# A change to a kernel

A Trainium2 kernel in Tile. Each change is traced through the code before it is run; then its result is given, and at the end why.

## The inputs

From the reference program:

~~~python
D_MODEL = 1024
BATCH = 1
SEQ = 1024
DEPTH = 1
DEC_BATCH = 8
DEC_SEQ = 4
PAST_LEN = 8192
PAGE_SIZE = 128
N_META = 16
D_FF = 2816
GLA_HEADS = 4
GLA_DK = D_MODEL // (2 * GLA_HEADS)
GLA_DV = D_MODEL // GLA_HEADS
GLA_GATE_RANK = 16
GLA_GATE_TAU = 16.0
GLA_CHUNK = 64
S5_WIDTH = D_MODEL
S5_GROUP = 16
S5_GROUPS = S5_WIDTH // S5_GROUP
S5_STATE = 64
EPS = 1e-6
IN_SPLITS = (GLA_HEADS * GLA_DK, GLA_HEADS * GLA_DK, GLA_HEADS * GLA_DV, GLA_HEADS * GLA_DV,
             GLA_GATE_RANK, S5_WIDTH, D_MODEL, D_MODEL)
IN_COLS = sum(IN_SPLITS)
kernel_name = "gla_s5_gated_hybrid_step"
F32 = jnp.float32
_first_inputs = setup_inputs
_narrow_inputs = setup_inputs
~~~

The reference program's inputs, by name, type and shape:

~~~text
x_prompt: float32 [1, 1024, 1024]
x_sample: float32 [8, 4, 1024]
state_gla: float32 [1, 8, 4, 128, 256]
state_s5_re: float32 [1, 8, 64, 64]
state_s5_im: float32 [1, 8, 64, 64]
meta_tokens: float32 [16, 1024]
norm_ffn1: float32 [1, 1024]
ffn1_w_gate: float32 [1, 1024, 2816]
ffn1_w_up: float32 [1, 1024, 2816]
ffn1_w_down: float32 [1, 2816, 1024]
norm_mix: float32 [1, 1024]
w_in: float32 [1, 1024, 6160]
gla_w_gate_up: float32 [1, 16, 512]
gla_b_gate: float32 [1, 512]
gla_norm: float32 [1, 1024]
gla_w_out: float32 [1, 1024, 1024]
s5_a_re: float32 [1, 64, 64]
s5_a_im: float32 [1, 64, 64]
s5_log_dt: float32 [1, 64]
s5_b_re: float32 [1, 64, 64, 16]
s5_b_im: float32 [1, 64, 64, 16]
s5_c_re: float32 [1, 64, 16, 64]
s5_c_im: float32 [1, 64, 16, 64]
s5_d: float32 [1, 64, 16]
s5_w_glu_a: float32 [1, 1024, 1024]
s5_w_glu_b: float32 [1, 1024, 1024]
w_out: float32 [1, 1024, 1024]
norm_ffn2: float32 [1, 1024]
ffn2_w_gate: float32 [1, 1024, 2816]
ffn2_w_up: float32 [1, 1024, 2816]
ffn2_w_down: float32 [1, 2816, 1024]
norm_final: float32 [1024]
~~~

## The kernel

This version passes the check below. Parts that the changes do not touch are left out, as marked.

~~~python
from contextlib import ExitStack
import numpy as np
import concourse.bass as bass
from concourse import mybir
from concourse.masks import make_identity
P = 128
FT, FR, I32 = mybir.dt.float32, mybir.dt.float32r, mybir.dt.int32
AF, OP = mybir.ActivationFunctionType, mybir.AluOpType
EPS = 1e-6
GATE_TAU = 16.0
QSCALE = 128 ** -0.5
MAGIC = 12582912.0
TWO_PI_HI = 6.28125
TWO_PI_LO = 0.0019353071795864769
class Ops:
    def __init__(self, nc):
        self.nc = nc
    def tt(self, out, a, b, op, eng=None):
        (eng or self.nc.vector).tensor_tensor(out=out, in0=a, in1=b, op=op)
    def mul(self, out, a, b, eng=None):
        self.tt(out, a, b, OP.mult, eng)
    def add(self, out, a, b, eng=None):
        self.tt(out, a, b, OP.add, eng)
    def sub(self, out, a, b, eng=None):
        self.tt(out, a, b, OP.subtract, eng)
    def ts(self, out, a, s1, op0, s2=None, op1=None, eng=None):
        kw = {} if op1 is None else dict(op1=op1)
        (eng or self.nc.vector).tensor_scalar(out=out, in0=a, scalar1=s1, scalar2=s2, op0=op0, **kw)
    def stt(self, out, a, s, b, op0, op1):
        self.nc.vector.scalar_tensor_tensor(out=out, in0=a, scalar=s, in1=b, op0=op0, op1=op1)
    def cmul(self, ore, oim, ar, ai, br, bi, t1, t2, engs=None):
        e1, e2 = engs or (None, None)
        self.mul(t1, ar, br, e1)
        self.mul(t2, ai, bi, e2)
        self.mul(ore, ar, bi, e1)
        self.mul(oim, ai, br, e2)
        self.add(oim, ore, oim, e2)
        self.sub(ore, t1, t2, e1)
# ... lines 39 to 69 left out
    k, th, q, wr, wi, t1, t2 = (T(n) for n in ("yk", "th", "q", "wr", "wi", "u1", "u2"))
# ... lines 71 to 89 left out
    for _ in range(3):
# ... lines 91 to 114 left out
def s5_powers(o, apr, api, L, br):
    (t1, t2) = L
    n = 1
    while n < 8:
        h = min(n, 8 - n)
        o.cmul(apr[:, n + 1:n + 1 + h], api[:, n + 1:n + 1 + h],
               apr[:, 1:1 + h], api[:, 1:1 + h],
               br(apr[:, n:n + 1], h), br(api[:, n:n + 1], h), t1[:, :h], t2[:, :h])
        n += h
        yield
class S5:
    NT = 146
    def __init__(self, ctx, tc, nc, A, ps_sm, par, ident, dram):
        self.tc, self.nc, self.A, self.ps_sm = tc, nc, A, ps_sm
        self.par, self.ident, self.dram = par, ident, dram
        self.o = Ops(nc)
        self.bp = ctx.enter_context(tc.tile_pool(name="s5base", bufs=1))
        b = self.bp
        self.apr = b.tile([P, 9, 32], FT, name="apr")
        self.api = b.tile([P, 9, 32], FT, name="api")
        self.cf = [b.tile([P, 32], FT, name=f"cf{i}") for i in range(2)]
        self.r8 = b.tile([P, 32], FT, name="r8")
        self.wp = [b.tile([P, 8, 32], FT, name=f"wp{i}") for i in range(2)]
        self.delta = b.tile([P, 16], FT, name="delta")
        self.pg = b.tile([64, 129], FT, name="pg")
        nc.sync.dma_start(self.pg, A["par2"])
        self.Ad = [dram.tile([8, 64, 64], FT, name=f"Ad{i}") for i in range(2)]
        self.kd = [dram.tile([P, 8, 16], FT, name=f"kd{i}") for i in range(8)]
        self.ub = [dram.tile([P, 8, self.NT], FT, name=f"ub{i}") for i in range(8)]
        self.yb = [dram.tile([P, 8, 138], FT, name=f"yb{i}") for i in range(8)]
    def base(self):
# ... lines 146 to 151 left out
        with self.tc.tile_pool(name="s5t", bufs=1) as tp:
            T = lambda n: tp.tile([P, 32], FT, name="a" + n)
# ... lines 154 to 156 left out
            nc.vector.tensor_copy(self.api[:, 1], d["Ei"])
            nc.gpsimd.memset(self.apr[:, 0], 1.0)
            nc.gpsimd.memset(self.api[:, 0], 0.0)
            nc.vector.tensor_copy(self.cf[0], d["cr"])
            nc.vector.tensor_copy(self.cf[1], d["ci"])
            L = [tp.tile([P, 4, 32], FT, name=f"L{i}") for i in range(2)]
            yield from s5_powers(o, self.apr, self.api, L, lambda a, h: a.to_broadcast([P, h, 32]))
            yield
            o.ts(self.r8, d["er"], 1.0, OP.add)
# ... lines 166 to 170 left out
            nc.vector.tensor_copy(w[1], d["wi"])
            src = w
            for i in range(-3, 8):
                dst = w if i < 0 else [self.wp[0][:, i], self.wp[1][:, i]]
                if i < 0 or i > 0:
                    o.mul(t1, src[0], src[0])
# ... lines 177 to 184 left out
                    o.mul(dst[1], dst[1], t1)
                else:
                    nc.vector.tensor_copy(dst[0], src[0])
                    nc.vector.tensor_copy(dst[1], src[1])
                src = dst
                yield
        with self.tc.tile_pool(name="s5t2", bufs=1) as tp:
            pg = self.pg
            def T2(n):
                one = n in ("dt",) or (n[0] == "d" and n != "den")
                return tp.tile([64, 1 if one else 64], FT, name="b" + n)
            d = yield from s5_base(o, nc, T2, pg[:, 0:64], pg[:, 64:128], pg[:, 128:129], [64, 64])
            pr = [tp.tile([64, 9, 64], FT, name=f"pr{i}") for i in range(2)]
            o.ts(pr[0][:, 1], d["Er"], 1.0, OP.add)
            nc.vector.tensor_copy(pr[1][:, 1], d["Ei"])
            L = [tp.tile([64, 4, 64], FT, name=f"LL{i}") for i in range(2)]
            yield from s5_powers(o, pr[0], pr[1], L, lambda a, h: a.to_broadcast([64, h, 64]))
            yield
            cp = [tp.tile([64, 8, 64], FT, name=f"cp{i}") for i in range(2)]
            crb, cib = (d[n][:, None, :].to_broadcast([64, 4, 64]) for n in ("cr", "ci"))
            nc.vector.tensor_copy(cp[0][:, 0], d["cr"])
            nc.vector.tensor_copy(cp[1][:, 0], d["ci"])
            for l in (1, 4):
                r = slice(l, l + 4)
                o.cmul(cp[0][:, r], cp[1][:, r], pr[0][:, r], pr[1][:, r], crb, cib, L[0], L[1])
                yield
            for i in range(2):
                for l in range(8):
                    nc.sync.dma_start(self.Ad[i][7 - l], cp[i][:, l])
            yield
    def open_pools(self, ctx, pool):
        self.tp = pool(ctx, "s5tab", bufs=2)
        self.wk = b = pool(ctx, "s5wk")
        nc, A = self.nc, self.A
        self.h0 = b.tile([P, 64, 8], FT, name="h0")
        self.xs = [b.tile([P, 32, 8], FT, name=f"xs{i}") for i in range(2)]
        self.fin = b.tile([P, 64], FT, name="fin")
        self.blk = [b.tile([P, 4, 32], FT, name=f"blk{i}") for i in range(2)]
        nc.sync.dma_start(self.h0, A["s5h0"])
        for t in self.blk:
            nc.gpsimd.memset(t, 0.0)
        self.u_done = set()
        self.toep = [self.wk.tile([P, 8, P], FT, name=f"toep{i}") for i in range(2)]
        for t in self.toep:
            nc.gpsimd.memset(t, 0.0)
        self.ust = [self.wk.tile([P, 8, self.NT], FT, name=n, bufs=2 if n == "U" else 1) for n in ("U", "ust")]
        for t in self.ust:
            nc.gpsimd.memset(t[:, 4:8, 0:8], 0.0)
            nc.gpsimd.memset(t[:, 0:4, 138:146], 0.0)
    def put_u(self, k, t0, n, ps, last):
        nc = self.nc
        st = self.ust[min(k, 1)]
        npr = min(1024, t0 + n) - t0
        c0 = 10 + t0 // 8
        nc.scalar.activation(out=st[:, :, c0:c0 + npr // 8],
                             in_=ps[:, 0:npr].rearrange("p (n s) -> p s n", s=8), func=AF.Copy)
        if last:
            smp = ps[:, npr:npr + 32].rearrange("p (n s) -> p s n", s=4)
            nc.scalar.activation(out=st[:, 0:4, 0:8], in_=smp, func=AF.Copy)
            nc.scalar.activation(out=st[:, 4:8, 138:146], in_=smp, func=AF.Copy)
            nc.scalar.activation(out=st[:, :, 8:10],
                                 in_=ps[:, npr + 32:npr + 48].rearrange("p (n s) -> p s n", s=8), func=AF.Copy)
            nc.scalar.dma_start(self.ub[k], st)
            self.u_done.add(k)
    def tables(self, k):
        nc, o, A, tp = self.nc, self.o, self.A, self.tp
        js = slice(4 * k, 4 * k + 4)
        v, g = nc.vector, nc.gpsimd
        at = [tp.tile([P, 512], FT, name=f"at{i}", bufs=1) for i in range(2)]
        bt = [tp.tile([P, 512], FT, name=f"bt{i}", bufs=1) for i in range(2)]
        for i in range(2):
            nc.sync.dma_start(at[i], self.Ad[i][:, 8 * k:8 * k + 8, :].rearrange("s g p -> s (g p)")[:, None, :]
                              .to_broadcast([8, 16, 512]))
            nc.sync.dma_start(bt[i], A[("s5bT_re", "s5bT_im")[i]][:, 512 * k:512 * k + 512][None, :, :]
                              .to_broadcast([8, 16, 512]))
        cb = [tp.tile([P, 4, 16], FT, name=f"cb{i}", bufs=1) for i in range(4)]
        for t, n in zip(cb, ("s5c_re", "s5c_im", "s5b_re", "s5b_im")):
            nc.sync.dma_start(t, A[n][:, js])
        yield
        ca = [tp.tile([P, 4, 9, 16], FT, name=f"ca{i}", bufs=1) for i in range(2)]
        t = [tp.tile([P, 4, 9, 16], FT, name=f"ct{i}", bufs=1) for i in range(2)]
# ... lines 266 to 275 left out
        u = [tp.tile([P, 4, 16], FT, name=f"bu{i}", bufs=1) for i in range(4)]
# ... lines 277 to 292 left out
        cx = tp.tile([P, 8, P], FT, name="cx")
# ... lines 294 to 300 left out
        kl = tp.tile([P, 8, 16], FT, name="kl", bufs=1)
# ... lines 302 to 304 left out
        rot = [tp.tile([P, 4, 130], FT, name=f"rot{i}") for i in range(2)]
        nc.gpsimd.memset(rot[0][:, :, 0:1], 1.0)
        nc.gpsimd.memset(rot[1][:, :, 0:1], 0.0)
        q = [tp.tile([P, 4, 9, 16], FT, name=f"ct{i}", bufs=1).rearrange("p a b c -> p (a b c)")[:, :256]
             .rearrange("p (j n) -> p j n", j=4) for i in range(2)]
# ... lines 310 to 322 left out
        bx = tp.tile([P, 8, 2, 64], FT, name="bx", bufs=1)
        bv = [bx[:, :, i, :] for i in range(2)]
        V = lambda a: a.rearrange("p (g q) -> p g q", q=64)
        for i in range(2):
            x = [tp.tile([P, 4, 9, 16], FT, name=f"ct{c}", bufs=1).rearrange("p a b c -> p (a b c)")[:, :512] for c in range(2)]
            o.mul(x[0], at[0], bt[i])
            o.mul(x[1], at[1], bt[1 - i], g)
            (o.sub, o.add)[i](bv[i], V(x[0]), V(x[1]))
            if i == 0:
                yield
        self.tab = getattr(self, "tab", {})
        self.tab[k] = (cx, bx, toep, rot)
    def loadu(self, k):
        assert k in self.u_done
        U = self.wk.tile([P, 8, self.NT], FT, name="U", bufs=2)
        ubv = self.ub[k].rearrange("(g c) s n -> s c g n", c=16)
        for s in range(8):
            self.nc.sync.dma_start(U[16 * s:16 * s + 16], ubv[s])
        self.U = getattr(self, "U", {})
        self.U[k] = U
    def states(self, k):
        nc, o, wk = self.nc, self.o, self.wk
        js = slice(4 * k, 4 * k + 4)
        v, g = nc.vector, nc.gpsimd
        cx, bx, toep, rot = self.tab.pop(k)
        U = self.U.pop(k)
        X = [wk.tile([P, 4, 138], FT, name=f"X{i}") for i in range(2)]
        d0 = wk.tile([P, 4, 130], FT, name="d0")
        nc.gpsimd.tensor_copy(d0, self.r8[:, js, None].to_broadcast([P, 4, 130]))
        nc.gpsimd.memset(d0[:, :, 0:1], 0.0)
        for b in range(4):
            px = self.ps_sm()
            for h in range(2):
                nc.tensor.matmul(px[:, h * 138:h * 138 + 138], bx[:, 2 * b + h].rearrange("p i q -> p (i q)"),
                                 U[:, 2 * b + h, 8:146], start=True, stop=True)
            for h in range(2):
                for i in range(2):
                    dst, src = X[i][64 * h:64 * h + 64, b], px[64 * i:64 * i + 64, h * 138:h * 138 + 138]
                    if h == 0 or i == 0:
                        nc.scalar.activation(out=dst, in_=src, func=AF.Copy)
                    else:
                        v.tensor_copy(dst, src)
        yield
        xr, xi = X[0][:, :, 0:130], X[1][:, :, 0:130]
        for i in range(2):
            g.tensor_copy(self.xs[i][:, js], X[i][:, :, 130:138])
        t = [wk.tile([P, 4, 130], FT, name=f"st{i}") for i in range(4)]
        o.mul(t[1], rot[1], xi, g)
        o.mul(t[0], rot[0], xr)
        o.mul(t[3], rot[1], xr, g)
        o.mul(t[2], rot[0], xi)
        yield
        G, S = (t[0], t[2]), (t[1], t[3])
        o.add(G[0], t[0], t[1])
        o.sub(G[1], t[2], t[3])
        F = lambda a: a.rearrange("p j n -> p (j n)")
        for i in range(2):
            v.tensor_tensor_scan(F(S[i]), F(d0), F(G[i]), 0.0, OP.mult, OP.add)
        yield
        HT = wk.tile([P, 8, 139], FT, name="HT", bufs=2)
        g.tensor_copy(HT[:, :, 0:8], self.h0[:, 8 * k:8 * k + 8])
        g.memset(HT[:, :, 8:9], 0.0)
        z = (xr, t[0], xi, t[2])
        o.mul(z[1], rot[1], S[1], g)
        o.mul(z[0], rot[0], S[0])
        o.mul(z[3], rot[0], S[1], g)
        o.mul(z[2], rot[1], S[0])
        HV = HT.rearrange("p (j h) n -> p h j n", h=2)
        yield
        for h in range(2):
            r = slice(64 * h, 64 * h + 64)
            o.sub(HV[0:64, h, :, 9:139], z[0][r], z[1][r])
            o.add(HV[64:128, h, :, 9:139], z[2][r], z[3][r])
        g.tensor_copy(self.fin[:, 8 * k:8 * k + 8, None], HT[:, :, 138:139])
        self.out_args = (toep, cx, HT, U)
    def outputs(self, k, dst):
        nc, wk = self.nc, self.wk
        v = nc.vector
        toep, cx, HT, U = self.out_args
        yield
        ysb = wk.tile([P, 8, 138], FT, name="ysb")
        for b in range(4):
            py = self.ps_sm()
            for h in range(2):
                q = 2 * b + h
                nc.tensor.matmul(py[:, h * 138:h * 138 + 138], toep[:, q], U[:, q, 0:138], start=True, stop=False)
                nc.tensor.matmul(py[:, h * 138:h * 138 + 138], cx[:, q], HT[:, q, 0:138], start=False, stop=True)
            nc.scalar.activation(out=ysb[:, 2 * b:2 * b + 2].rearrange("p g n -> p (g n)"), in_=py[:, :276], func=AF.Copy)
            if b == 1:
                yield
        ybv = self.yb[k].rearrange("(g c) t n -> t c g n", c=16)
        for s in range(8):
            nc.sync.dma_start(ybv[s], ysb[16 * s:16 * s + 16])
        yield
        yield
        yt = wk.tile([P, 8, 138], FT, name="ysb")
        nc.sync.dma_start(yt, self.yb[k])
        yield
        yield
        y5 = wk.tile([P, NT2], FT, name="y5")
        nc.scalar.activation(out=y5[:, 0:1024].rearrange("p (n s) -> p s n", s=8), in_=yt[:, :, 10:138], func=AF.Gelu_apprx_tanh)
        nc.scalar.activation(out=y5[:, 1024:1056].rearrange("p (n s) -> p s n", s=4), in_=yt[:, 0:4, 0:8], func=AF.Gelu_apprx_tanh)
        nc.scalar.dma_start(dst, y5)
    def finish(self):
        nc, o = self.nc, self.o
        nc.sync.dma_start(self.A["o_s5fin"], self.fin)
        q = [self.wk.tile([P, 4, w], FT, name=n).rearrange("p j n -> p (j n)")[:, :256].rearrange("p (j b) -> p j b", b=8)
             for n, w in (("st0", 130), ("st1", 130), ("st2", 130), ("st3", 130), ("X0", 138), ("X1", 138))]
        nc.sync.dma_start(q[4], self.A["s5h0p_re"])
        nc.sync.dma_start(q[5], self.A["s5h0p_im"])
        ar, ai = (x[:, 4, :, None].to_broadcast([P, 32, 8]) for x in (self.apr, self.api))
        o.cmul(q[0], q[1], ar, ai, q[4], q[5], q[2], q[3])
        for i in range(2):
            o.add(q[i], q[i], self.xs[i])
            nc.sync.dma_start(self.A["o_s5smp"][i], q[i])
CH3 = [(0, 256), (256, 384), (640, 432)]
CH2 = [(0, 256), (256, 384), (640, 416)]
NMAX = 432
NT3, NT2 = 1072, 1056
FGROUPS = [[4 * i + j for j in range(4)] for i in range(5)] + [[20, 21]]
class Weights:
    AHEAD_SPLIT, AHEAD_LOAD = 2, 4
    def __init__(self, ctx, tc, nc, src, order):
        self.nc, self.src, self.order = nc, src, order
        self.rp = ctx.enter_context(tc.tile_pool(name="wraw", bufs=2))
        self.hp = ctx.enter_context(tc.tile_pool(name="wspl", bufs=3))
        self.nl = self.ns = 0
        self.raw, self.hl = {}, {}
    def load_to(self, n):
        while self.nl <= min(n, len(self.order) - 1):
            t = self.rp.tile([P, 1024], FT, name="wr")
            self.nc.sync.dma_start(t, self.src[self.order[self.nl]])
            self.raw[self.nl] = t
            self.nl += 1
    def split_to(self, n):
        while self.ns <= min(n, len(self.order) - 1):
            self.load_to(self.ns)
            r = self.raw.pop(self.ns)
            h = self.hp.tile([P, 1024], FR, name="wh")
            l = self.hp.tile([P, 1024], FR, name="wl")
            self.nc.scalar.activation(out=h, in_=r, func=AF.Copy)
            self.nc.vector.tensor_tensor(out=l, in0=r, in1=h.bitcast(FT), op=OP.subtract)
            self.hl[self.ns] = (h, l)
            self.ns += 1
    def get(self, i, oldest=None):
        first = i if oldest is None else oldest
        self.split_to(i)
        self.split_to(first + self.AHEAD_SPLIT)
        self.load_to(first + self.AHEAD_LOAD)
        for k in [k for k in self.hl if k < first]:
            del self.hl[k]
        return self.hl[i]
def build(ctx, tc, nc, A):
    o = Ops(nc)
    v, g, act, pe = nc.vector, nc.gpsimd, nc.scalar, nc.tensor
    E = ctx.enter_context
    def pool(ctx_, name, bufs=1, side="left"):
        return ctx_.enter_context(tc.tile_pool(name=name, bufs=bufs, side=side, reuse_waits="tile"))
    cs = pool(ctx, "const")
    dram = E(tc.tile_pool(name="scratch", bufs=1, space=bass.MemoryType.DRAM))
    ps = E(tc.tile_pool(name="psum", bufs=4, space=bass.MemoryType.PSUM))
    def ps_mm():
        return ps.tile([P, 512], FT, name="mm")
    def ps_sm():
        return ps.tile([P, 512], FT, name="sm")
    par = cs.tile([P, 148], FT, name="par")
    ident = cs.tile([P, P], FT, name="ident")
    eps = cs.tile([P, 1], FT, name="eps")
    one1 = cs.tile([P, 1], FT, name="one1")
# ... lines 492 to 494 left out
    W = Weights(ctx, tc, nc, A["wst"], A["order"])
    xa = pool(ctx, "acts")
    class Sched:
        def __init__(self):
            self.gens, self.n, self.q = [], 0, []
        def later(self, d, fn):
            self.q.append((self.n + d, fn))
        def slot(self):
            self.n += 1
            due = [f for (t, f) in self.q if t <= self.n]
            self.q = [(t, f) for (t, f) in self.q if t > self.n]
            for f in due:
                f()
            for gen in list(self.gens):
                if next(gen, "end") == "end":
                    self.gens.remove(gen)
        def flush(self):
            while self.q:
                self.slot()
        def drain(self, *gens):
            while any(x in self.gens for x in gens) if gens else self.gens:
                self.slot()
        def add(self, gen, wait=0):
            if wait:
                self.later(wait, lambda: self.gens.append(gen))
            else:
                self.gens.append(gen)
            return gen
    sch = Sched()
    def new_x(ch):
        return [tuple(xa.tile([P, 8, n], FR, name=f"x{i}{c}") for i in "hl") for c, (t0, n) in enumerate(ch)]
    def split(xh, xl, t, eng=None):
        act.activation(out=xh, in_=t, func=AF.Copy)
        (eng or v).tensor_tensor(out=xl, in0=t, in1=xh.bitcast(FT), op=OP.subtract)
    def group(ws, x, n, off=0, nk=8):
        p = ps_mm()[:, :n]
        wh, wl = ws
        for k in range(nk):
            b = slice(P * (off + k), P * (off + k + 1))
            xh, xl = x[k]
            pe.matmul(p, wh[:, b], xh, start=(k == 0), stop=False)
            pe.matmul(p, wh[:, b], xl, start=False, stop=False)
            pe.matmul(p, wl[:, b], xh, start=False, stop=(k == nk - 1))
        return p
    def xk(x, c):
        return [(x[c][0][:, k], x[c][1][:, k]) for k in range(8)]
    def tiles(jobs, ch, x, head=False, pair=False):
        jobs = list(jobs)
        seq = []
        cs_ = range(len(ch))
        if head:
            a, b = jobs[:2]
            seq += [(j, c, a[0]) for j in (a, b) for c in cs_[:-1]]
            seq += [(a, cs_[-1], a[0]), (b, cs_[-1], None)]
            jobs = jobs[2:]
        if pair:
            for a, b in zip(jobs[::2], jobs[1::2]):
                seq += [(j, c, a[0]) for c in cs_ for j in (a, b)]
        else:
            seq += [(j, c, None) for j in jobs for c in cs_]
        for (i, ev), c, old in seq:
            p = group(W.get(i, old), xk(x(c), c), ch[c][1])
            ev(c, ch[c][0], ch[c][1], p)
            sch.slot()
    def rsqrt(tp, src, n, scale, rows=P):
        x, y, t = (tp.tile([P, 4], FT, name=f"rq{i}", bufs=2)[:rows, :n] for i in range(3))
        s = tp.tile([P, 4], I32, name="rqs", bufs=2)[:rows, :n]
# ... lines 562 to 565 left out
        for _ in range(3):
            if n == 1:
                o.ts(t, y, y, OP.mult, x, OP.mult)
                o.ts(y, t, 1.5, OP.add, y, OP.mult)
            else:
                o.mul(t, y, y)
                o.mul(t, t, x)
                o.stt(y, t, 1.5, y, OP.add, OP.mult)
        return y
    class Norm:
        def __init__(self, tp, ch, h, gcol, out=None):
            self.tp, self.ch, self.h, self.gcol, self.out = tp, ch, h, gcol, out
            self.acc, self.x = {}, {}
            self.done = set()
        def add(self, c, m):
            n = self.ch[c][1]
            if c not in self.acc:
                self.acc[c] = self.tp.tile([P, NMAX], FT, name="nacc", bufs=2)[:, :n]
                act.activation(out=self.acc[c], in_=self.h[c][:, m], func=AF.Square)
            else:
                q = self.tp.tile([P, NMAX], FT, name="nsq", bufs=2)[:, :n]
                act.activation(out=q, in_=self.h[c][:, m], func=AF.Square)
                o.add(self.acc[c], self.acc[c], q)
        def sums(self, c):
            n = self.ch[c][1]
            self.cuts = [min(j, n - P) for j in range(0, n, P)]
            p = ps_sm()
            for j, q in enumerate(self.cuts):
                pe.matmul(p[:, j:j + 1], self.acc[c][:, q:q + P], one1, start=True, stop=True)
            self.rs = rsqrt(self.tp, p[:, 0:len(self.cuts)], len(self.cuts), 1.0 / 1024)
        def apply(self, c):
            t0, n = self.ch[c]
            r = ps_sm()[:, :n]
            for j, q in enumerate(self.cuts):
                pe.matmul(r[:, q:q + P], self.rs[:, j:j + 1].to_broadcast([P, P]), ident, start=True, stop=True)
            if self.out is None:
                self.x[c] = tuple(xa.tile([P, 8, n], FR, name=f"x{i}{c}") for i in "hl")
            for k in range(8):
                t = self.tp.tile([P, NMAX], FT, name="at", bufs=2)[:, :n]
                o.stt(t, self.h[c][:, k], par[:, self.gcol + k:self.gcol + k + 1], r, OP.mult, OP.mult)
                if self.out is None:
                    split(self.x[c][0][:, k], self.x[c][1][:, k], t, eng=g if k % 2 else v)
                else:
                    nc.sync.dma_start(self.out[:, k, t0:t0 + n], t)
            self.done.add(c)
        def fin(self, c, d=None):
            if d is None:
                self.sums(c)
                self.apply(c)
            else:
                sch.later(d, lambda: self.sums(c))
                sch.later(d + 1, lambda: self.apply(c))
        def get(self, c):
            while c not in self.done:
                sch.slot()
            return self.x
    def ffn(i, ch, h, xget, tp, nxt, corder):
        cs_ = range(len(ch))
        for gi, fs in enumerate(FGROUPS):
            kf = len(fs)
            nm = 8 // kf
            ah, al, sg = {}, {}, {}
            def ev_gate(c, t0, n, p, f):
                sg[c, f] = tp.tile([P, NMAX], FT, name="sg", bufs=4)
                act.activation(out=sg[c, f][:, :n], in_=p, func=AF.Silu)
            def ev_up(c, t0, n, p, f):
                t = tp.tile([P, NMAX], FT, name="at", bufs=2)[:, :n]
                o.mul(t, p, sg.pop((c, f))[:, :n])
                ah[c, f] = tp.tile([P, n], FR, name=f"ah{c}{f % 4}")
                al[c, f] = tp.tile([P, n], FR, name=f"al{c}{f % 4}")
                split(ah[c, f], al[c, f], t)
            jobs = []
            for f in fs:
                jobs.append((i, lambda c, t0, n, p, f=f: ev_gate(c, t0, n, p, f)))
                jobs.append((i + 1, lambda c, t0, n, p, f=f: ev_up(c, t0, n, p, f)))
                i += 2
            tiles(jobs, ch, xget, head=gi == 0)
            last = gi == len(FGROUPS) - 1
            def down(c, m):
                n = ch[c][1]
                p = group(W.get(i + m // nm, i if last else None), [(ah[c, f], al[c, f]) for f in fs], n,
                          off=(m % nm) * kf, nk=kf)
                o.stt(h[c][:, m], p, 0.5, h[c][:, m], OP.mult, OP.add)
            if not last:
                for m in range(8):
                    for c in cs_:
                        down(c, m)
                        sch.slot()
            else:
                for c in corder:
                    for m in range(8):
                        down(c, m)
                        nxt.add(c, m)
                        sch.slot()
                    nxt.fin(c, 3)
            i += 8 // nm
        return i
    hsp = dram.tile([P, 8, NT2], FT, name="h_spill")
    s5ctx = ctx.enter_context(ExitStack())
    c1 = ExitStack()
    hp = pool(c1, "h1", side="right")
    tp = pool(c1, "f1", side="right")
    h = [hp.tile([P, 8, n], FT, name=f"h{c}") for c, (t0, n) in enumerate(CH3)]
    for q in range(4):
        nc.sync.dma_start(h[0][:, 2 * q:2 * q + 2], A["xT"][:, 2 * q:2 * q + 2, 0:CH3[0][1]])
    nc.sync.dma_start(par, A["par"])
    W.load_to(0)
    for q in range(2):
        nc.sync.dma_start(h[1][:, 4 * q:4 * q + 4], A["xT"][:, 4 * q:4 * q + 4, CH3[1][0]:CH3[2][0]])
    W.load_to(1)
    for q in range(2):
        nc.sync.dma_start(h[2][:, 4 * q:4 * q + 4], A["xT"][:, 4 * q:4 * q + 4, CH3[2][0]:])
    n1 = Norm(tp, CH3, h, 0)
    for c in range(3):
        for m in range(8):
            n1.add(c, m)
        if c == 0:
            W.split_to(0)
            n1.fin(c)
        else:
            if c == 1:
                W.split_to(1)
            n1.fin(c, 2 * c - 1)
    s5 = S5(s5ctx, tc, nc, A, ps_sm, par, ident, dram)
    sch.add(s5.base(), wait=12)
    n2 = Norm(tp, CH3, h, 8)
    wi = ffn(0, CH3, h, n1.get, tp, n2, (0, 1, 2))
    sch.drain()
    while 2 not in n2.done:
        sch.slot()
    for c, (t0, n) in enumerate(CH2):
        nc.sync.dma_start(hsp[:, :, t0:t0 + n], h[c][:, :, :n])
    c1.close()
    ga = dram.tile([8, P, NT2], FT, name="gate_a")
    gb = dram.tile([8, P, NT2], FT, name="gate_b")
    y5d = dram.tile([8, P, NT2], FT, name="y5")
    c1 = ExitStack()
    tp = pool(c1, "p2")
    s5.open_pools(c1, pool)
    def s5_chain():
        for _ in s5.tables(0):
            yield
        for k in range(8):
            s5.loadu(k)
            yield
            gens = [s5.states(k)] + ([s5.tables(k + 1)] if k < 7 else [])
            while gens:
                for x in list(gens):
                    if next(x, "end") == "end":
                        gens.remove(x)
                if gens:
                    yield
            sch.add(s5.outputs(k, y5d[k]))
    sch.add(s5_chain())
    tiles([(wi + k, lambda c, t0, n, p, k=k: s5.put_u(k, t0, n, p, c == 2)) for k in range(8)], CH3, n2.get, head=True)
    wi += 8
    def ev_gate(c, t0, n, p, dst, m):
        t = tp.tile([P, NMAX], FT, name="gt", bufs=2)[:, :n]
        act.activation(out=t, in_=p, func=AF.Sigmoid)
        nc.scalar.dma_start(dst[m, :, t0:t0 + n], t)
    x2 = [n2.x[c] for c in range(3)]
    xg = [(a[:, :, :n], b[:, :, :n]) for (a, b), (t0, n) in zip(x2, CH2)]
    tiles([(wi + 8 * q + m, lambda c, t0, n, p, d=d, m=m: ev_gate(c, t0, n, p, d, m))
           for q, d in enumerate((gb, ga)) for m in range(8)], CH2, lambda c: xg)
    wi += 16
    sch.drain()
    s5.finish()
    c1.close()
    s5ctx.close()
    ogd = dram.tile([8, P, NT2], FT, name="og")
    tpool = pool(ctx, "tmp")
    tmp = lambda name: tpool.tile([P, NMAX], FT, name=name, bufs=2)
    cg = ExitStack()
    gp = pool(cg, "glr", side="right")
    glr = gp.tile([P, NT3], FT, name="glr")
    gup = gp.tile([P, 512], FT, name="gup")
    with ExitStack() as c1:
        tp = pool(c1, "glw", side="right")
        for q in range(8):
            nc.sync.dma_start(gup[16 * q:16 * q + 16], A["gate_up"])
        glw = tp.tile([P, 8, 16], FT, name="glw")
        nc.sync.dma_start(glw, A["w_glr"])
        gl2 = tp.tile([P, 8, P], FR, name="gl2")
# ... lines 749 to 751 left out
        o.sub(wv[:, :, :, 1], src, wv[:, :, :, 0].bitcast(FT))
        for c, (t0, n) in enumerate(CH3):
            p = ps_mm()[:, :n]
            for k in range(8):
                pe.matmul(p, gl2[:, k], x2[c][0][:, k], start=(k == 0), stop=False)
                pe.matmul(p, gl2[:, k], x2[c][1][:, k], start=False, stop=(k == 7))
            act.activation(out=glr[:, t0:t0 + n], in_=p, func=AF.Copy)
            sch.slot()
    tp = pool(cg, "gla", side="right")
    t_ = lambda sh, name, dt=FT, bufs=1: tp.tile(sh, dt, name=name, bufs=bufs)
    cm = t_([P, P], "cmask", I32)
# ... lines 763 to 784 left out
    PT = [t_([P, P], f"PT{i}") for i in range(2)]
# ... lines 786 to 791 left out
    def blocks(t):
        return (t[:, 0:1024].rearrange("p (i t) -> p i t", t=P), t[:, 1024:1056].rearrange("p (i t) -> p i t", t=4))
    def prep(hd, D):
        B = t_([P, NT3], "B")
        G = t_([P, NT3], "G")
# ... lines 797 to 799 left out
        pp = []
        for c, (t0, n) in enumerate(CH3):
            r = slice(32 * c, 32 * c + 32)
            pp.append(ps_sm()[:, :n])
            pe.matmul(pp[c], gup[r, P * hd:P * hd + P], glr[r, t0:t0 + n], start=True, stop=True)
        for c, (t0, n) in enumerate(CH3):
            act.activation(out=B[:, t0:t0 + n], in_=pp[c], func=AF.Abs, bias=bg)
            o.ts(G[:, t0:t0 + n], pp[c], bg, OP.add, 0.0, OP.min)
# ... lines 808 to 823 left out
        G = t_([P, NT3], "G")
# ... lines 825 to 831 left out
        G = t_([P, NT3], "G")
# ... lines 833 to 839 left out
    def win(i):
        t = P * i if i < 8 else NT3 - P
        c = max(c for c in range(3) if CH3[c][0] <= t)
        return c, t - CH3[c][0], t
    def gla(hd, D):
        qc, kc, qi, kd = D["E"]
# ... lines 846 to 849 left out
        def A_(i):
            c, q, t = win(i)
            r = slice(t, t + P)
            p = ps_sm()
            pe.matmul(p[:, 0:P], kc[:, r], qc[:, r], start=True, stop=True)
            pe.transpose(p[:, P:2 * P], kd[:, r], ident)
            if i < 8:
                pt = PT[i % 2]
                v.copy_predicated(pt, cm, p[:, 0:P])
            else:
                pt = PTs
                v.copy_predicated(pt, sm, p[:, 80:112])
            kt = t_([P, P], "kt", bufs=2) if i < 8 else t_([P, P], "kt8")
            act.activation(out=kt, in_=p[:, P:2 * P], func=AF.Copy)
            st["pt", i], st["kt", i] = pt, kt
        def norm_rows(p, rows):
            sq = t_([P, 256], "sq")
            ss = t_([P, 1], "ss", bufs=2)
            act.activation(out=sq[:rows], in_=p, func=AF.Square, accum_out=ss[:rows])
            rs = rsqrt(tp, ss[:rows], 1, 1.0 / 256, rows)
            on = t_([P, 256], "on", bufs=2)
            act.activation(out=on[:rows], in_=p, func=AF.Copy, scale=rs)
            return on
        def B_(i):
            c, q, t = win(i)
            p = ps_sm()
            S = st["S"]
# ... lines 877 to 886 left out
        def C_(i):
            on = st.pop(("on", i))
            n = P if i < 8 else 32
            t = P * i
            sr = D["sr"]
            p = ps_sm()
            for e in range(2):
                pe.transpose(p[:, e * n:e * n + n], on[:n, P * e:P * e + P], ident[:n, :n])
            f = t_([P, 2, P], "ogf", bufs=2)[:, :, :n]
            for e in range(2):
                o.stt(f[:, e], p[:, e * n:e * n + n], par[:, 16 + 2 * hd + e:17 + 2 * hd + e], sr[:, e, t:t + n], OP.mult, OP.mult)
            nc.sync.dma_start(ogd[2 * hd:2 * hd + 2, :, t:t + n].rearrange("e p t -> p e t"), f)
# ... lines 899 to 907 left out
        S = t_([P, 256], "S", bufs=2)
# ... lines 909 to 946 left out
    def window(hd, wi, prev):
        D = {}
# ... lines 949 to 969 left out
        def ev_k(c, t0, n, p):
            for e in (kc, kd):
                o.mul(e[:, t0:t0 + n], p, e[:, t0:t0 + n])
        def ev_q(c, t0, n, p):
            for e in (qc, qi):
                o.stt(e[:, t0:t0 + n], p, QSCALE, e[:, t0:t0 + n], OP.mult, OP.mult)
        tiles([(wi + 2, ev_k), (wi + 3, ev_q)], CH3, lambda c: x2)
        if prev is not None:
            sch.drain(prev)
        sr = t_([P, 2, NT2], "sr")
        D["sr"] = sr
        gen = sch.add(gla(hd, D), wait=2)
        def ev_r(c, t0, n, p, e):
            t = tmp("ta")[:, :n]
            act.activation(out=t, in_=p, func=AF.Sigmoid)
            o.mul(sr[:, e, t0:t0 + n], p, t)
        tiles([(wi + 4 + e, lambda c, t0, n, p, e=e: ev_r(c, t0, n, p, e)) for e in range(2)], CH2, lambda c: xg,
              pair=hd == 3)
        return wi + 6, gen
    gen = None
    for hd in range(4):
        wi, gen = window(hd, wi, gen)
    s5d = dram.tile([8, P, NT2], FT, name="s5o")
    y5 = new_x(CH2)
    q = 0
    for c, (t0, n) in enumerate(CH2):
        m = 1024 // n
        for k0 in range(0, 8, m):
            s = t_([P, NT3], f"E{q % 4 + 1}a")[:, :m * n].rearrange("p (k t) -> p k t", t=n)
            q += 1
            nc.sync.dma_start(s, y5d[k0:k0 + m, :, t0:t0 + n].rearrange("k p t -> p k t"))
            for k in range(m):
                split(y5[c][0][:, k0 + k], y5[c][1][:, k0 + k], s[:, k])
    sgb, zb = {}, {}
    seq = [(m, c) for m in range(8) for c in range(3)]
    def load_z(j):
        if j < len(seq):
            m, c = seq[j]
            t0, n = CH2[c]
            zb[m, c] = tmp("tb")[:, :n]
            nc.sync.dma_start(zb[m, c], gb[m, :, t0:t0 + n])
    def ev_b(c, t0, n, p, m):
        t = tmp("ta")[:, :n]
        act.activation(out=t, in_=p, func=AF.Sigmoid)
        o.mul(t, t, zb.pop((m, c)))
        load_z(3 * m + c + 2)
        sgb[m, c] = t
    def ev_a(c, t0, n, p, m):
        t = sgb.pop((m, c))
        o.mul(t, p, t)
        nc.sync.dma_start(s5d[m, :, t0:t0 + n], t)
    def glu(ms):
        tiles([(wi + 2 * m + e, lambda c, t0, n, p, m=m, ev=ev: ev(c, t0, n, p, m))
               for m in ms for e, ev in enumerate((ev_b, ev_a))], CH2, lambda c: y5, pair=True)
    load_z(0)
    load_z(1)
    glu(range(3))
    sch.drain()
    cg.close()
    ch2 = ExitStack()
    h2 = pool(ch2, "h2", side="right")
    h = [h2.tile([P, 8, CH2[c][1]], FT, name=f"g{c}") for c in range(2)]
    cm_ = ExitStack()
    mp = pool(cm_, "mrg", side="right")
    og = [tuple(mp.tile([P, 8, n], FR, name=f"o{i}{c}") for i in "hl") for c, (t0, n) in enumerate(CH2)]
    def load_og():
        st = []
        for c, (t0, n) in enumerate(CH2):
            for k0 in range(0, 8, 2):
                s = mp.tile([P, 2, NMAX], FT, name="ogs", bufs=3)[:, :, :n]
                nc.sync.dma_start(s, ogd[k0:k0 + 2, :, t0:t0 + n].rearrange("k p t -> p k t"))
                st.append((c, k0, s))
                if len(st) > 2:
                    c_, k_, s_ = st.pop(0)
                    for k in range(2):
# ... lines 1045 to 1050 left out
        for c in range(2):
            t0, n = CH2[c]
            nc.sync.dma_start(h[c], hsp[:, :, t0:t0 + n])
            yield
    sch.add(load_og())
    glu(range(3, 8))
    wi += 16
    sch.drain()
    mg = new_x(CH2)
    ld = {}
    def load_m(j):
        if j < len(seq):
            m, c = seq[j]
            t0, n = CH2[c]
            a, b = tmp("ta")[:, :n], tmp("tb")[:, :n]
            nc.sync.dma_start(a, ga[m, :, t0:t0 + n])
            nc.sync.dma_start(b, s5d[m, :, t0:t0 + n])
            ld[m, c] = (a, b)
    def ev_m(c, t0, n, p, m):
        a, b = ld.pop((m, c))
        t = mp.tile([P, NMAX], FT, name="mt", bufs=2)[:, :n]
        o.mul(t, p, a)
        o.add(t, t, b)
        load_m(3 * m + c + 2)
        split(mg[c][0][:, m], mg[c][1][:, m], t)
    load_m(0)
    load_m(1)
    tiles([(wi + m, lambda c, t0, n, p, m=m: ev_m(c, t0, n, p, m)) for m in range(8)], CH2, lambda c: og)
    wi += 8
    cm_.close()
    tp = pool(ch2, "f2", side="right")
    h.append(tp.tile([P, 8, CH2[2][1]], FT, name="g2"))
    nc.sync.dma_start(h[2], hsp[:, :, CH2[2][0]:])
    n3 = Norm(tp, CH2, h, 24)
    def w_out(m, c, j):
        p = group(W.get(j), xk(mg, c), CH2[c][1])
        o.add(h[c][:, m], p, h[c][:, m])
        n3.add(c, m)
        sch.slot()
    for m in range(8):
        for c in range(2):
            w_out(m, c, wi + m)
    n3.fin(0, 1)
    n3.fin(1, 3)
    for m in range(8):
        w_out(m, 2, wi + 8 + m)
    n3.fin(2, 3)
    wi += 16
    n4 = Norm(tp, CH2, h, 32, out=A["o_y"])
    wi = ffn(wi, CH2, h, n3.get, tp, n4, (2, 1, 0))
    sch.flush()
    assert wi == len(A["order"])
    ch2.close()
def _pair(x):
    r = x.shape[2:]
    y = x.reshape((32, 2, 64) + r).transpose((1, 2, 0) + tuple(range(3, 3 + len(r))))
    return np.ascontiguousarray(y.reshape((128, 32) + r))
def _mtiles(w):
    n = w.shape[1] // P
    return w.reshape(8, P, n, P).transpose(2, 1, 0, 3).reshape(n, P, 1024)
def _ffn_tiles(wg, wu, wd):
    g, u = _mtiles(wg), _mtiles(wu)
    d = wd.reshape(22, P, 8, P)
    out = []
    for fs in FGROUPS:
        for f in fs:
            out += [g[f], u[f]]
        nm = 8 // len(fs)
        for m in range(0, 8, nm):
            out.append(d[fs[0]:fs[-1] + 1, :, m:m + nm].transpose(1, 2, 0, 3).reshape(P, 1024))
    return out
def _arrays(x):
    x = {k: np.asarray(v) for k, v in x.items()}
    one = {k: v[0] for k, v in x.items()}
    w_in = one["w_in"]
    q, k, v, r, gl, u, ga, gb = np.split(w_in, np.cumsum([512, 512, 1024, 1024, 16, 1024, 1024]), axis=1)
    t = _ffn_tiles(one["ffn1_w_gate"], one["ffn1_w_up"], one["ffn1_w_down"])
    t += list(_mtiles(u)) + list(_mtiles(gb)) + list(_mtiles(ga))
    vt = v.reshape(2, 4, P, 4, 256).transpose(3, 0, 2, 1, 4).reshape(4, 2, P, 1024)
    kt, qt, rt = _mtiles(k), _mtiles(q), _mtiles(r)
    for h in range(4):
        t += [vt[h, 0], vt[h, 1], kt[h], qt[h], rt[2 * h], rt[2 * h + 1]]
    at, bt = _mtiles(one["s5_w_glu_a"]), _mtiles(one["s5_w_glu_b"])
    for m in range(8):
        t += [bt[m], at[m]]
    t += list(_mtiles(one["gla_w_out"])) + list(_mtiles(one["w_out"]))
    n_o = len(t)
    t += _ffn_tiles(one["ffn2_w_gate"], one["ffn2_w_up"], one["ffn2_w_down"])
    order = list(range(n_o)) + list(range(n_o - 8, n_o)) + list(range(n_o, len(t)))
    tok = np.concatenate([x["x_prompt"][0], x["x_sample"].reshape(32, 1024), x["meta_tokens"]], 0)
    fm = lambda a: a.reshape(8, P).T
    par = np.concatenate([
        fm(one["norm_ffn1"]), fm(one["norm_mix"]), fm(one["gla_norm"]), fm(one["norm_ffn2"]), fm(x["norm_final"]),
        one["gla_b_gate"].reshape(4, P).T, fm(one["s5_d"].reshape(-1)),
        _pair(one["s5_a_re"]), _pair(one["s5_a_im"]), _pair(np.repeat(one["s5_log_dt"][:, None], 64, 1))], 1)
    sr, si = one["state_s5_re"], one["state_s5_im"]
    arrays = dict(
        wst=np.stack(t), xT=tok.T.reshape(8, P, NT3).transpose(1, 0, 2), par=par,
# ... lines 1149 to 1156 left out
        s5h0p_re=_pair(sr.transpose(1, 2, 0)), s5h0p_im=_pair(si.transpose(1, 2, 0)))
    return {k: np.ascontiguousarray(a) for k, a in arrays.items()}, order
_OUTS = dict(o_y=(P, 8, NT2), o_s5fin=(P, 64), o_s5smp=(2, P, 32, 8), o_glap=(4, P, 256), o_glas=(4, P, 8, 256))
def _results(o):
    y = o["o_y"].transpose(2, 1, 0).reshape(NT2, 1024)
    f = o["o_s5fin"]
    s = o["o_s5smp"].reshape(2, 2, 64, 32, 8).transpose(0, 4, 3, 1, 2).reshape(2, 1, 8, 64, 64)
    return (y[None, :1024], y[1024:].reshape(8, 4, 1024), o["o_glap"][None, None],
            f[:64].T[None, None], f[64:].T[None, None],
            o["o_glas"].transpose(2, 0, 1, 3)[None], s[0], s[1])
def kernel(**inputs):
# ... lines 1168 to 1170 left out
    nc = _bacc.Bacc("TRN2", target_bir_lowering=False, num_devices=1)
    ins, order = _arrays(inputs)
    arrays, A = {}, {"order": order}
    for name, a in ins.items():
        arrays[name] = a
        A[name] = nc.dram_tensor(name, a.shape, mybir.dt.from_np(a.dtype), kind="ExternalInput").ap()
    for name, shape in _OUTS.items():
        A[name] = nc.dram_tensor(name, shape, FT, kind="ExternalOutput").ap()
    with _tile.TileContext(nc) as tc, ExitStack() as ctx:
        ctx.enter_context(tc.manual_schedule())
        build(ctx, tc, nc, A)
    r = _run(nc, [arrays], core_ids=[0])
    return tuple(np.ascontiguousarray(a) for a in _results(r.results[0]))
~~~

## The check

Each version is built for the chip and then run in the instruction-level simulator with its race detector on. The run must end, and the outputs must be finite and agree with the reference within bounds. A version can fail by a data race, a semaphore race, a deadlock, NaN or inf, wrong values, a read of memory that it has not written, or a refusal by the build. The simulator fills memory that was never written with NaN and refuses most reads of bytes that still belong to an earlier tile. Tile gives a tile its slot at its first write; tiles of one tag take their slots in the order in which the code first writes them, while other ready work may be reordered; a deadlock over slots is found when the kernel is built. The race detector takes semaphore waits and drains, with what follows from them, as order. Queue order serves between TensorE's matmuls and transposes, except in the row-tile case below; on another engine it does not order a compute instruction's write after an earlier compute instruction's read, whatever the distance. It also counts as data races, when nothing orders them, two engines on one PSUM bank and 32-partition quadrant, reads included; two matmuls from different row tiles of one tiling mode into one bank and quadrant; and two Pool instructions in which different Q7 cores both read or both write the same 16 partitions, the cores being counted from each operand's start partition. A wait on an engine's compute instruction covers its earlier compute instructions. Most reads of SBUF or PSUM bytes last written under another tensor's name are refused, padding included.

## Change 1, to the kernel above

~~~diff
--- before.py
+++ after.py
@@ -212,6 +212,13 @@
                 for l in range(8):
                     nc.sync.dma_start(self.Ad[i][7 - l], cp[i][:, l])
             yield
+    def open_u(self, ctx, pool):
+        self.up = pool(ctx, "s5u")
+        self.u_done = set()
+        self.ust = [self.up.tile([P, 8, self.NT], FT, name=n, bufs=2 if n == "U" else 1) for n in ("U", "ust")]
+        for t in self.ust:
+            self.nc.gpsimd.memset(t[:, 4:8, 0:8], 0.0)
+            self.nc.gpsimd.memset(t[:, 0:4, 138:146], 0.0)
     def open_pools(self, ctx, pool):
         self.tp = pool(ctx, "s5tab", bufs=2)
         self.wk = b = pool(ctx, "s5wk")
@@ -223,14 +230,9 @@
         nc.sync.dma_start(self.h0, A["s5h0"])
         for t in self.blk:
             nc.gpsimd.memset(t, 0.0)
-        self.u_done = set()
         self.toep = [self.wk.tile([P, 8, P], FT, name=f"toep{i}") for i in range(2)]
         for t in self.toep:
             nc.gpsimd.memset(t, 0.0)
-        self.ust = [self.wk.tile([P, 8, self.NT], FT, name=n, bufs=2 if n == "U" else 1) for n in ("U", "ust")]
-        for t in self.ust:
-            nc.gpsimd.memset(t[:, 4:8, 0:8], 0.0)
-            nc.gpsimd.memset(t[:, 0:4, 138:146], 0.0)
     def put_u(self, k, t0, n, ps, last):
         nc = self.nc
         st = self.ust[min(k, 1)]
@@ -334,7 +336,7 @@
         self.tab[k] = (cx, bx, toep, rot)
     def loadu(self, k):
         assert k in self.u_done
-        U = self.wk.tile([P, 8, self.NT], FT, name="U", bufs=2)
+        U = self.up.tile([P, 8, self.NT], FT, name="U", bufs=2)
         ubv = self.ub[k].rearrange("(g c) s n -> s c g n", c=16)
         for s in range(8):
             self.nc.sync.dma_start(U[16 * s:16 * s + 16], ubv[s])
@@ -439,7 +441,7 @@
 CH2 = [(0, 256), (256, 384), (640, 416)]
 NMAX = 432
 NT3, NT2 = 1072, 1056
-FGROUPS = [[4 * i + j for j in range(4)] for i in range(5)] + [[20, 21]]
+FGROUPS = [[0, 1]] + [[4 * i + j + 2 for j in range(4)] for i in range(5)]
 class Weights:
     AHEAD_SPLIT, AHEAD_LOAD = 2, 4
     def __init__(self, ctx, tc, nc, src, order):
@@ -575,7 +577,7 @@
     class Norm:
         def __init__(self, tp, ch, h, gcol, out=None):
             self.tp, self.ch, self.h, self.gcol, self.out = tp, ch, h, gcol, out
-            self.acc, self.x = {}, {}
+            self.acc, self.x, self.pend = {}, {}, None
             self.done = set()
         def add(self, c, m):
             n = self.ch[c][1]
@@ -583,10 +585,16 @@
                 self.acc[c] = self.tp.tile([P, NMAX], FT, name="nacc", bufs=2)[:, :n]
                 act.activation(out=self.acc[c], in_=self.h[c][:, m], func=AF.Square)
             else:
+                self.lag()
                 q = self.tp.tile([P, NMAX], FT, name="nsq", bufs=2)[:, :n]
                 act.activation(out=q, in_=self.h[c][:, m], func=AF.Square)
-                o.add(self.acc[c], self.acc[c], q)
+                self.pend = (self.acc[c], q)
+        def lag(self):
+            if self.pend is not None:
+                o.add(self.pend[0], self.pend[0], self.pend[1])
+                self.pend = None
         def sums(self, c):
+            self.lag()
             n = self.ch[c][1]
             self.cuts = [min(j, n - P) for j in range(0, n, P)]
             p = ps_sm()
@@ -601,7 +609,7 @@
             if self.out is None:
                 self.x[c] = tuple(xa.tile([P, 8, n], FR, name=f"x{i}{c}") for i in "hl")
             for k in range(8):
-                t = self.tp.tile([P, NMAX], FT, name="at", bufs=2)[:, :n]
+                t = self.tp.tile([P, NMAX], FT, name="at", bufs=3)[:, :n]
                 o.stt(t, self.h[c][:, k], par[:, self.gcol + k:self.gcol + k + 1], r, OP.mult, OP.mult)
                 if self.out is None:
                     split(self.x[c][0][:, k], self.x[c][1][:, k], t, eng=g if k % 2 else v)
@@ -629,10 +637,10 @@
                 sg[c, f] = tp.tile([P, NMAX], FT, name="sg", bufs=4)
                 act.activation(out=sg[c, f][:, :n], in_=p, func=AF.Silu)
             def ev_up(c, t0, n, p, f):
-                t = tp.tile([P, NMAX], FT, name="at", bufs=2)[:, :n]
+                t = tp.tile([P, NMAX], FT, name="at", bufs=3)[:, :n]
                 o.mul(t, p, sg.pop((c, f))[:, :n])
-                ah[c, f] = tp.tile([P, n], FR, name=f"ah{c}{f % 4}")
-                al[c, f] = tp.tile([P, n], FR, name=f"al{c}{f % 4}")
+                ah[c, f] = tp.tile([P, n], FR, name=f"ah{c}{fs.index(f)}")
+                al[c, f] = tp.tile([P, n], FR, name=f"al{c}{fs.index(f)}")
                 split(ah[c, f], al[c, f], t)
             jobs = []
             for f in fs:
@@ -641,23 +649,30 @@
                 i += 2
             tiles(jobs, ch, xget, head=gi == 0)
             last = gi == len(FGROUPS) - 1
-            def down(c, m):
+            def down(c, m, i):
                 n = ch[c][1]
-                p = group(W.get(i + m // nm, i if last else None), [(ah[c, f], al[c, f]) for f in fs], n,
+                p = group(W.get(i + m // nm), [(ah[c, f], al[c, f]) for f in fs], n,
                           off=(m % nm) * kf, nk=kf)
                 o.stt(h[c][:, m], p, 0.5, h[c][:, m], OP.mult, OP.add)
             if not last:
                 for m in range(8):
                     for c in cs_:
-                        down(c, m)
+                        down(c, m, i)
                         sch.slot()
             else:
-                for c in corder:
-                    for m in range(8):
-                        down(c, m)
+                for m in range(8):
+                    for c in corder[:2]:
+                        down(c, m, i)
                         nxt.add(c, m)
                         sch.slot()
-                    nxt.fin(c, 3)
+                i += 8 // nm
+                for c, d in zip(corder, (1, 3)):
+                    nxt.fin(c, d)
+                for m in range(8):
+                    down(corder[2], m, i)
+                    nxt.add(corder[2], m)
+                    sch.slot()
+                nxt.fin(corder[2], 2)
             i += 8 // nm
         return i
     hsp = dram.tile([P, 8, NT2], FT, name="h_spill")
@@ -690,11 +705,11 @@
     sch.add(s5.base(), wait=12)
     n2 = Norm(tp, CH3, h, 8)
     wi = ffn(0, CH3, h, n1.get, tp, n2, (0, 1, 2))
-    sch.drain()
-    while 2 not in n2.done:
-        sch.slot()
+    s5.open_u(s5ctx, pool)
     for c, (t0, n) in enumerate(CH2):
         nc.sync.dma_start(hsp[:, :, t0:t0 + n], h[c][:, :, :n])
+    u_jobs = [(wi + k, lambda c, t0, n, p, k=k: s5.put_u(k, t0, n, p, c == 2)) for k in range(8)]
+    tiles(u_jobs[:2], CH3, n2.get, head=True)
     c1.close()
     ga = dram.tile([8, P, NT2], FT, name="gate_a")
     gb = dram.tile([8, P, NT2], FT, name="gate_b")
@@ -703,21 +718,28 @@
     tp = pool(c1, "p2")
     s5.open_pools(c1, pool)
     def s5_chain():
-        for _ in s5.tables(0):
+        for _, _y in enumerate(s5.tables(0)):
             yield
+            if _ == 4:
+                s5.loadu(0)
+        prev = None
         for k in range(8):
-            s5.loadu(k)
-            yield
             gens = [s5.states(k)] + ([s5.tables(k + 1)] if k < 7 else [])
+            n = 0
             while gens:
                 for x in list(gens):
                     if next(x, "end") == "end":
                         gens.remove(x)
+                n += 1
+                if n == 4 and k < 7:
+                    s5.loadu(k + 1)
                 if gens:
                     yield
-            sch.add(s5.outputs(k, y5d[k]))
+            while prev in sch.gens:
+                yield
+            prev = sch.add(s5.outputs(k, y5d[k]))
     sch.add(s5_chain())
-    tiles([(wi + k, lambda c, t0, n, p, k=k: s5.put_u(k, t0, n, p, c == 2)) for k in range(8)], CH3, n2.get, head=True)
+    tiles(u_jobs[2:], CH3, n2.get)
     wi += 8
     def ev_gate(c, t0, n, p, dst, m):
         t = tp.tile([P, NMAX], FT, name="gt", bufs=2)[:, :n]
@@ -1125,6 +1147,7 @@
     w_in = one["w_in"]
     q, k, v, r, gl, u, ga, gb = np.split(w_in, np.cumsum([512, 512, 1024, 1024, 16, 1024, 1024]), axis=1)
     t = _ffn_tiles(one["ffn1_w_gate"], one["ffn1_w_up"], one["ffn1_w_down"])
+    n1 = len(t)
     t += list(_mtiles(u)) + list(_mtiles(gb)) + list(_mtiles(ga))
     vt = v.reshape(2, 4, P, 4, 256).transpose(3, 0, 2, 1, 4).reshape(4, 2, P, 1024)
     kt, qt, rt = _mtiles(k), _mtiles(q), _mtiles(r)
@@ -1136,7 +1159,9 @@
     t += list(_mtiles(one["gla_w_out"])) + list(_mtiles(one["w_out"]))
     n_o = len(t)
     t += _ffn_tiles(one["ffn2_w_gate"], one["ffn2_w_up"], one["ffn2_w_down"])
-    order = list(range(n_o)) + list(range(n_o - 8, n_o)) + list(range(n_o, len(t)))
+    n_f = n_o + n1
+    order = (list(range(n1)) + list(range(n1 - 4, n_o)) + list(range(n_o - 8, n_o))
+             + list(range(n_o, n_f)) + list(range(n_f - 4, n_f)))
     tok = np.concatenate([x["x_prompt"][0], x["x_sample"].reshape(32, 1024), x["meta_tokens"]], 0)
     fm = lambda a: a.reshape(8, P).T
     par = np.concatenate([
~~~

### Trace

1. The hunks in order.
 - `open_u`: new pool "s5u" in `s5ctx`, tags U (2 bufs) and ust, with four memsets moved there from `open_pools`. `loadu` takes U from `self.up`.
 - `FGROUPS`: the pair group comes first, then five groups of four.
 - `Norm`: the accumulate add is delayed in `pend` and flushed by `lag`. Tag "at" goes from 2 to 3 bufs.
 - `ffn`: names use `fs.index(f)`. `down` takes `i`. The last group runs two chunks, then the third with the weights read again.
 - `build`: the drain and the wait for n2 go, `open_u` and two u jobs run before `c1.close()`.
 - `s5_chain`: `loadu` moves earlier and outputs are kept apart.
 - `_arrays`: `order` repeats four tiles after each ffn.

2. Weight indices. Group 0 has kf=2, nm=4: 4 weights for gate/up and 2 for down. Each later group has kf=4, nm=2: 8 and 4. `_ffn_tiles` emits the same list, so n1=66. The last group reads i..i+3, then `i += 8 // nm` and four more. `order` gives 0..65, then 62..65, then 66 onward, so `wi`=70 maps to u tile 0. The tail `range(n_f - 4, n_f)` does the same for ffn2, and n_f = n_o + n1 is len(t). The assert holds. `get(i)` with oldest None drops only k<i, and m//2 never decreases within a pass. Head mode holds a, b and one ahead: 3 wspl bufs, enough.

3. Names ah{c}{0..3}: in group [2..5], `f % 4` would no longer track position, but `fs.index(f)` is used for both tiles, and each `ev_up` runs inside its own group's loop. Distinct tags per group.

4. Is each square added exactly once before its sum? n2: m=0 writes acc0, acc1. m=1: add(0,1) leaves (acc0,q); add(1,1) flushes it and leaves (acc1,q). At m=7 (acc1,q) remains. add(2,0) takes the first branch, no flush. sums(0) flushes acc1's, acc0 being complete. add(2,1) then pends acc2. sums(1) at slot 3 reads a complete acc1. sums(2) flushes its own. For n1, add(2,1) flushes acc1's last square before sums(1). n4 has the order (2,1,0), same pattern. `nsq` has 2 bufs and only one q pends: enough.

5. `cuts` and `rs` are shared. Delays: sums(0) 1, apply(0) 2, sums(1) 3, apply(1) 4; chunk 2 comes eight slots later with 2 and 3. No interleaving.

6. nacc has 2 bufs. acc[2] is first written in add(2,0), before the code emits sums(0), which reads acc[0]. Can this be a cycle? The Square into acc[2] waits for the release of acc[0]. Those matmuls need acc[0]'s adds and a PSUM tile, none of which depends on acc[2]. A held write with later ready work on other engines going ahead has no cycle here. The kernel's own `w_out` sequence shows the builder accepts that emission order: n3.add(2,0) before the slot that runs sums(0). The new flush adds only a vector add on acc[1].

7. n2.apply(0) writes xh0/xl0 during the last down pass. n1.x[0] was last read in that group's gate/up jobs, emitted before. Good. The spill reads h with its columns final, since every `down` is emitted before it.

8. Removed drain: is `s5.base()` over when `open_u` enters a left pool? It starts at slot 12. The ffn gives 132 gate/up slots plus 144 down slots. Printed yields number 11 in the loop, 3+3 in powers and a handful more, with `s5_base` partly unseen; 260 slots are ample. Chunk 2 of n2 is finished by `get(2)` at the fifth job, before `c1.close()`.

9. Space with s5u and h1/f1 open together, in bytes per partition. Left: par 592, ident 512, two columns padded to 64, wraw 8192, wspl 24576, acts 68608, s5base 5344, s5u 3*4672=14016; sum 121904. Right: h1 34304, nacc 3456, nsq 3456, at 5184, sg 6912, ah/al 34304, rq/rqs 256; sum 87872. Total 209776 against about 208 KiB: about 3,000 spare. During `s5t2` the left has 107888 less the unknown: pr, LL and cp are 10752, so 107888+87872+10752=206512, leaving about 6,300 for `s5_base` temporaries (24 of 256 B). Their number is partly left out; seven are visible in the tuple, plus Er, Ei, er, cr, ci, den and the like. Nothing printed exceeds it.

10. u tiles: put_u(0) writes ust[0] (tag U), put_u(1) writes "ust", as head order wants two separate stages. The memsets in `open_u` come first, and the activations at last fill columns 0:8 and 138:146 of the other halves, 8:10, and 10:138: all 146 columns are written. `u_done` is created in `open_u`, before the first put_u. The third-chunk test c == 2 still comes last per k.

11. Chain. loadu(0) runs after the fifth yield of `tables(0)`. How many yields `tables` has is left out; two are printed and four hidden stretches exist. `states` has 4 yields, so its loop has at least 5 trips and n==4 always happens; U[k+1] is there before `states(k+1)` pops it. u_jobs 2..7 finish every 3 slots, the last at slot 18, so the assert holds.

12. U lifetime. Say outputs(k-1) is added in slot s; states(k) makes trip 1 in s and trip 4 in s+3. outputs reads U[k-1] in s+2 (b=0,1) and s+3 (b=2,3). The chain is ahead in `gens`, so loadu(k+1) is emitted before the b=2,3 matmuls. With 2 bufs U[k+1] needs U[k-1]'s slot. Cycle? Those matmuls need toep, cx, HT, PSUM and ysb, whose earlier user is finished because of `while prev in sch.gens`. Nothing emitted between the loads and them is a load they need. The sync queue is held briefly and PE frees it. No cycle.

13. `toep` is persistent, two tiles alternating by k presumably. tables(k+1) now starts in slot s rather than s+1, so a toep write in its step 4 or before would precede the b=2,3 reads in emission. The write is in lines left out, after the ca, bu, cx and kl work; it is not printed at which step. The `_ == 4` condition is consistent with at least five yields. No failure follows from printed lines.

14. out_args: outputs(k) reads it in its first step, one slot after being added; states(k+1) sets it on its fifth trip at s+4. When the chain stalls on prev, no new states run. Final `sch.drain()` empties chain and outputs before `finish`.

15. Weighing: no fault is certain. The riskiest new access is the U reload against outputs(k-1), closed by tile tracking on `U[:, q, 0:138]` and the absence of a cycle; next is the unseen toep step, then the space margin. Forecast: the version should pass.

Verdict before the run: it passes the check (chance of passing: 76 in 100).

### Result

The version passed the check.

## Why change 1 passed

A near version deadlocked:

~~~text
DeadlockException: Deadlock detected!
Tile ysb_11187 (needed by I-11193, InstActivation from kernel.py::412) is waiting for a slot of tag 'ysb' (without tag= or offset=, a tile's tag is its name) of pool 's5wk' (bufs=1); all of that tag's slots are held by ysb_11157.
Tile wr_11204 (needed by I-11205, InstDMACopy from kernel.py::456) is waiting for a slot of tag 'wr' (without tag= or offset=, a tile's tag is its name) of pool 'wraw' (bufs=2); all of that tag's slots are held by wr_10950, wr_11094.
If the tiles on a line above must be live at the same time, raise bufs= for their tag or give some of them another tag.
  line 1201, in kernel: with _tile.TileContext(nc) as tc, ExitStack() as ctx:
~~~

From that version to this one:

~~~diff
--- before.py
+++ after.py
@@ -723,4 +723,5 @@
             if _ == 4:
                 s5.loadu(0)
+        prev = None
         for k in range(8):
             gens = [s5.states(k)] + ([s5.tables(k + 1)] if k < 7 else [])
@@ -735,5 +736,7 @@
                 if gens:
                     yield
-            sch.add(s5.outputs(k, y5d[k]))
+            while prev in sch.gens:
+                yield
+            prev = sch.add(s5.outputs(k, y5d[k]))
     sch.add(s5_chain())
     tiles(u_jobs[2:], CH3, n2.get)
~~~

The easiest break was tag `ysb` of pool `s5wk`, which has one slot and serves both `ysb` and `yt` in `outputs`. Count from slot s, when `outputs(6)` is added: it first runs in s+1, writes `ysb` in s+2, loads `yt` in s+5 and reads it with the Gelu activations in s+7.

The change drops the yield after `loadu`, so `states(7)` starts in s. With no `tables` beside it, its five trips end in s+4. Without the wait, `outputs(7)` is added there and writes `ysb` in s+6, one slot before the Gelu that frees `yt`. Both are ScalarE instructions. The blocked Copy stands first, so the slot is never freed. The message shows this shape: `ysb_11187`, needed by activation I-11193, waits on `ysb_11157`. That the pair is k=7 on k=6 is likely, since the message does not name k. The `wr_11204` wait is likely a consequence: raw weights are released only after ScalarE's copy in `split_to`.

`while prev in sch.gens: yield` adds the next outputs only when the previous one has ended. `prev = None` starts the test. In the earlier kernel the extra yield moved the second `ysb` to s+7, behind the Gelu, because `outputs(6)` stands earlier in `gens`. The deciding rule, one slot held until its last reader has finished, with each engine's instructions kept in written order by `tc.manual_schedule()`, comes from the code and the message.

On a chip. No chip run of this version is shown, and a pass in the simulator leaves that open.

The trace in hindsight. The forecast was right. Step 12 carries the deciding fact, that the earlier user of `ysb` is finished "because of `while prev in sch.gens`", but only as a side remark in a check of U. It never traced `yt` in the same slot at s+5 and s+7, and step 15 named the U reload as the riskiest access. Step 11 is false: "four hidden stretches exist" in `tables`; five are marked left out. Step 9 is slightly off: its 5344 for s5base pads `pg` from 516 to 544 bytes, but `par` stays at 592, which pads to 608 by the same rule, so each total that counts `par` rises by 16 bytes and the spare is about 3,000. The other terms of step 9 and the slot counts in steps 8, 12 and 14 hold on recount. Steps 8, 9, 11 and 13 leaned on left-out lines of `s5_base` and `tables`; the pass settles the space doubt and, for the simulator, the `toep` order.

To carry over. When a yield is removed from interleaved generators, recount, for each one-slot tag used twice in a generator, whether the next generator's first write is emitted before the previous one's last read, especially on the shortest trip where a companion generator is absent.
